# A change to a kernel

A Trainium2 kernel in raw Bass. Each change is traced through the code before it is run; then its result is given, and at the end why.

## The inputs

From the reference program:

~~~python
D_MODEL = 1024
BATCH = 1
SEQ = 256
DEPTH = 4
N_MIXERS = 3
BLOCK = 128
N_BUCKETS = 32
MAX_DISTANCE = 128
N_BIAS_CH = 16
DA_HEADS = 8
DA_QK_DIM = 64
DA_V_DIM = 2 * DA_QK_DIM
SB_HEADS = 16
SB_DIM = D_MODEL // SB_HEADS
SW_Q_HEADS = 16
SW_KV_HEADS = 4
SW_DIM = 64
SW_WINDOW = 128
D_FF = 2752
CONV_W = 3
EPS = 1e-6
NEG = -1e30
N_A = (DEPTH + 2) // 3
N_B = (DEPTH + 1) // 3
N_C = DEPTH // 3
DEPTH_2 = 1
PLE_DIM = 256
D_POOL = 512
POOL_WINDOWS = (2, 4, 8, 16)
N_POOL_GROUPS = len(POOL_WINDOWS)
POOL_GROUP = D_POOL // N_POOL_GROUPS
D_ATTN = D_MODEL - D_POOL
N_HEADS = 8
HEAD_DIM = D_ATTN // N_HEADS
MOBA_BLOCK = 256
MOBA_TOPK = 3
Q_CHUNK = 32
NUM_BUCKETS = 32
D_FF_2 = 2816
CONV_WIDTH = 3
D_IN = D_POOL + 3 * D_ATTN
_drawn_inputs = setup_inputs
def setup_inputs(seed=0):
    out = dict(first_inputs(seed))
    for name, value in second_inputs(seed + 1).items():
        if name != "x":
            out[name + "_2"] = value
    return out
def setup_inputs(seed=0):
    import zlib
    import numpy as np
    out = dict(_drawn_inputs(seed))
    spreads = {}
    factors = {'sw_sinks': 4.085, 'conv_b_2': 5.066}
    for name, (base, spread) in spreads.items():
        noise = np.random.default_rng([zlib.crc32(name.encode()), seed]).standard_normal(out[name].shape)
        drawn = base * np.exp(spread * noise) if base else spread * noise
        out[name] = __import__('jax').numpy.asarray(drawn.astype(out[name].dtype))
    for name, factor in factors.items():
        out[name] = (out[name] * factor).astype(out[name].dtype)
    return out
~~~

## The kernel

This version passes the check below. Parts that the changes do not touch are left out, as marked.

~~~python
from contextlib import ExitStack
import numpy as np
import concourse.bass as bass
import concourse.mybir as mybir
from concourse.alu_op_type import AluOpType as ALU
F32 = mybir.dt.float32
F32R = mybir.dt.float32r
ACT = mybir.ActivationFunctionType
P = 128
S = 256
QB = 128
D = 1024
DT = D // P
FT = 22
RING = 3
# ... lines 16 to 18 left out
CAUSAL = QB + S
# ... lines 20 to 41 left out
AHEAD = 5
HIGH = 4
# ... lines 44 to 61 left out
def build(nc, xT, w_std, params, consts, lam, onehot, tables, pT, out):
    ctx = ExitStack()
    with ctx:
        def sb(name, shape, dt=F32):
            return ctx.enter_context(nc.sbuf_tensor(name, shape, dt))
        def sem(name):
            return ctx.enter_context(nc.semaphore(name))
# ... lines 69 to 72 left out
        h_hi = sb("h_hi", [P, DT, S], F32R)
        h_lo = sb("h_lo", [P, DT, S], F32R)
        act_both = sb("act_both", [P, FT, 2, S], F32R)
        act_hi, act_lo = act_both[:, :, 0, :], act_both[:, :, 1, :]
# ... lines 77 to 79 left out
        ident, ones = cst[:, 0:P], cst[:, P:2 * P]
        neg_tri, neg_ones = cst[:, 2 * P:3 * P], cst[:, 3 * P:4 * P]
        proj = sb("proj", [P, 4, S])
        vtok = sb("vtok", [P, 2, S])
        tmp = sb("tmp", [P, 12, S])
        sq = sb("sq", [P, 2, 2 * S])
        acc = sb("acc", [P, 2 * S])
        rstd = sb("rstd", [P, S])
# ... lines 88 to 99 stand in the diff
        val_bank = banks[3:6]
        sc = banks[3:5]
        tp = banks[5:7]
        ov = banks[7]
# ... lines 104 to 107 left out
        used = sem("used")
        bank_free = sem("bank_free")
# ... lines 110 to 117 left out
        lam_dots = sem("lam_dots")
        lam_exp = sem("lam_exp")
        tile6_done = sem("tile6_done")
        x_part = sem("x_part")
# ... lines 122 to 134 stand in the diff
        raw_used = sem("raw_used")
        first_scaled = sem("first_scaled")
        hf_done = sem("hf_done")
        h_hi_done = sem("h_hi_done")
# ... lines 139 to 150 left out
        dve_step = sem("dve_step")
# ... lines 152 to 187 left out
        def param(name, k=0, width=1):
            at = PARAM[name] + k
            return par[:, bass.ds(at, width)] if not isinstance(at, int) else par[:, at:at + width]
# ... lines 191 to 196 left out
        def first_scaled_count(ffn, v):
            return 2 * ffn + v + 1
        def raw_count(app, k):
            return app * DT + k + 1
        def raw_engine(app, k):
            if app > 8:
                return int(k not in (1, 3, 5))
            return int(app == 0 or k >= 6 or (app % 2 and k % 2))
        def raw_lo_count(app, k):
            e = raw_engine(app, k)
            return sum(raw_engine(a, t) == e for a in range(app + 1) for t in range(DT if a < app else k + 1))
# ... lines 208 to 211 left out
        def slot_of(c0, k):
            return (c0 + k) % RING
        def weights_of(layer, c):
            return c + (DOWN - DT) * layer + (layer == 5)
        def weight_slot(layer, c):
            return weights_of(layer, c) % SLOTS
# ... lines 218 to 223 left out
        def is_one(name):
            return name in ("wo0", "wo1", "wo2", "wo3")
        SUMS = {}
        added = parts = 0
        for name, singles in ([("x", False)]
# ... lines 229 to 235 stand in the diff
            if is_single(name):
                return (j, j + 1), (0, S), j % 2
            if j < 3:
                return (2 * j, 2 * j + 2), (0, 2 * S), j % 2
            return (j + 3, j + 4), ((j - 3) * S, (j - 2) * S), 1
        def vec_copy(t):
            pair = (tmp[0:16, 0:2, :], tmp[0:16, 2:4, :], vtok[0:16, :, :])[t]
# ... lines 243 to 245 left out
        def _(sp):
# ... lines 247 to 266 left out
        def _(act):
            split = [1]
            def split_to(c):
                for n in range(split[0], min(c + 1, CHUNKS)):
                    if n >= SLOTS:
                        act.wait_ge(used, WEIGHTS[n - SLOTS] + 1)
                    act.wait_ge(arrived[n % RAW], n // RAW * 16 + 16)
                    act.copy(w_hi[:, n % SLOTS, :], w_raw[:, n % RAW, :]).then_inc(hi_ready, 1)
                    split[0] = n + 1
            def ahead(c, lead=RING):
                split_to(weights_of(layer, c) + lead)
# ... lines 278 to 287 stand in the diff
                if name == "down3":
                    act.activation(sq[:, n, S:2 * S], source, ACT.Square, scale=root_gain[:, a:a + 1])
                act.activation(sq[:, n, to:end], source, ACT.Square).then_inc(sq_ready, 1)
            chained = [0]
            def chain(ins):
# ... lines 293 to 302 stand in the diff
                act.activation(rstd[:, :], rstd[:, :], ACT.Exp, scale=-0.5).then_inc(rstd_done, 1)
                chain(act.activation(tmp[:, 0, :], ov[:, 0:S], ACT.Ln, bias=odd[:, 7:8], scale=1.0 / D))
                act.activation(tmp[:, 0, :], tmp[:, 0, :], ACT.Exp, scale=-0.5).then_inc(final_rstd, 1)
            def split_h(app):
                for k in range(DT):
                    act.wait_ge(hf_done, app * DT + k + 1)
                    if k < DT - 1:
                        act.wait_ge(raw_used, raw_count(app, k) - app)
                    else:
                        act.wait_ge(used, first_chunk[app] + 1)
                    act.copy(h_hi[:, k, :], hf[:, k, :]).then_inc(h_hi_done, 1)
            def raw_high(app, k):
                act.mul(h_hi[:, k, :], x[:, k, :], gain_of(app, k)).then_inc(raw_hi, 1)
# ... lines 316 to 318 left out
            def exps(s_half, slot, sink):
# ... lines 320 to 323 left out
                for m in range(2):
                    for qb, (a, b) in enumerate(((0, QB), (QB, CAUSAL))):
                        n = 2 * m + qb
                        last = act.activation(prob[:, slot, m, a:b], prob[:, slot, m, a:b], ACT.Exp,
                                              bias=small[:, slot, 1, n:n + 1],
                                              accum_out=small[:, slot, 2, n:n + 1])
                last.then_inc(exp_done, 1)
            def copy_probT(s_half, slot, maps):
                act.wait_ge(trans_done, s_half + 1)
                for m in range(maps):
                    last = act.copy(probT[:, slot, m, :], tp[m][:, 0:CAUSAL])
# ... lines 335 to 343 left out
            def head_rms(d_half, slot):
                act.wait_ge(head_stat, d_half + 1)
                act.activation(u_sb[:, 2 + slot, :], tp[1][:, 0:S], ACT.Ln, bias=odd[:, 7:8],
                               scale=1.0 / P).then_inc(head_rstd, 1)
# ... lines 348 to 394 left out
            for kind, c0, n in STAGES:
                if kind in ("da", "sb", "sw", "mix"):
# ... lines 397 to 485 left out
                    elif kind == "sb":
# ... lines 487 to 499 left out
                        def a_exps(b, slot):
                            act.wait_ge(cum_done, b + slot + 1)
                            bank = (sc, tp)[slot]
# ... lines 503 to 537 left out
                    else:
                        def evac_q(c, pair):
                            act.wait_ge(used, c + 1)
                            act.mul(proj[:, 2 * pair:2 * pair + 2, :].rearrange("p a b -> p (a b)"),
                                    pj[c % RING][:, :], 0.125).then_inc(bank_free, 1)
                        act.wait_ge(bank_free, RING + c0 + 1)
                        ahead(c0)
# ... lines 545 to 556 stand in the diff
                            if j < 6:
                                exps(s + 2, j % 2, j + 3)
                            if j in (1, 3):
                                evac_q(c0 + 4 + j // 2, j // 2)
                            mix_high(q, j)
                            if j < 4:
                                ahead(c0 + 3 + j, HIGH)
                        half += 8
                        s_half += 8
                elif kind == "wo":
                    name = f"wo{layer}"
                    last_bank = val_bank[slot_of(c0, 3)]
                    def squared(k):
                        if layer < 4:
                            if k == 3:
                                act.wait_ge(x_part, layer + 1)
                            else:
                                act.wait_ge(bank_free, RING + c0 + min(k, 3) + 1)
                            squares(name, k)
                            return
                        if k == 3:
                            act.wait_ge(tile6_done, layer + 1)
                        else:
                            act.wait_ge(used, c0 + min(k, 3) + 1)
                        (a, b), _, _ = sum_part(name, k)
# ... lines 582 to 594 stand in the diff
                    squared(1)
                    raw(2, 3)
                    if layer == 4:
                        ahead(c0 + 1, AHEAD)
                    squared(2)
# ... lines 600 to 621 stand in the diff
                elif kind == "up":
                    convs = 2 if ffn < 4 else 1
                    def half_step(j, c, slot):
                        act.wait_ge(used, c + 1)
                        act.wait_ge(act_free, j + ffn * FT + 1)
                        at = j * 8 + PARAM["conv"] + ffn * FT * 8
                        act.activation(cgate[:, slot, :], pj[slot][:, 0:S], ACT.Identity, bias=par[:, at + 3:at + 4],
                                       scale=par[:, at + 2:at + 3]).then_inc(conv_init, 2)
# ... lines 630 to 633 left out
                    def step(j, c, slot, split):
# ... lines 635 to 638 left out
                        act.wait_ge(used, c + 1)
                        act.wait_ge(act_free, n_ + 1)
                        for v in range(convs):
                            bank, to = ((pj, cgate), (val_bank, cval))[v]
# ... lines 643 to 645 left out
                            source = u_sb[:, v, :] if isinstance(j, int) and j == 0 else bank[slot][:, 0:S]
                            if isinstance(j, int) and j == 0:
                                act.wait_ge(first_scaled, first_scaled_count(ffn, v))
                            act.activation(to[:, slot, :], source, ACT.Identity,
                                           bias=col(3), scale=col(2)).then_inc(conv_init, 1)
# ... lines 651 to 694 left out
        def _(dve):
# ... lines 696 to 705 left out
            def ahead(c, lead=RING):
                split_to(weights_of(layer, c) + lead)
            def add_squares(name, j):
                n = sum_part(name, j)[2]
                total = acc[:, 0:S]
                dve.wait_ge(sq_ready, SUMS[name][1] + j + 1)
                if name == "down3":
                    total = acc[:, :]
                    terms = [(total, sq[:, n, :])]
                    before = j
                elif is_single(name):
                    terms = [(total, sq[:, n, 0:S])]
                    before = j
                else:
                    terms = [(total, sq[:, n, 0:S]), (total, sq[:, n, S:2 * S])]
                    before = max(2 * j - 1, 0)
                    if j == 0:
                        terms = [(sq[:, n, 0:S], sq[:, n, S:2 * S])]
                    elif j >= 3:
                        terms = [(total, sq[:, n, (j - 3) * S:(j - 2) * S])]
                        before = j + 2
                for k, (a, b) in enumerate(terms):
                    if SUMS[name][0] + before + k:
                        dve.wait_ge(acc_done, SUMS[name][0] + before + k)
                    if j == 0 and is_single(name):
                        dve.tensor_copy(total, b).then_inc(acc_done, 1)
                    else:
                        dve.tensor_tensor(total, a, b, ALU.add).then_inc(acc_done, 1)
# ... lines 734 to 745 left out
            def raw_low(app, k):
                dve.wait_ge(raw_hi, raw_count(app, k))
                dve.scalar_tensor_tensor(h_lo[:, k, :], x[:, k, :], gain_of(app, k), h_hi[:, k, :].bitcast(F32),
                                         ALU.mult, ALU.subtract).then_inc(raw_lo[1], 1)
# ... lines 750 to 755 left out
            def take_scores(half, s_half, turn, slot, sink):
# ... lines 757 to 759 left out
                for m in range(2):
                    table = (act_hi, act_lo)[m]
                    for qb, (a, b, keys) in enumerate(((0, QB, QB), (QB, CAUSAL, S))):
                        n = 2 * m + qb
                        bias = table[:, 8 + slot, keys - 1::-1].bitcast(F32)
                        last = dve.tensor_tensor_reduce(prob[:, slot, m, a:b], sc[m][:, a:b],
# ... lines 766 to 782 left out
            def divide(s_half, slot, sink, base, lam_col=None):
                dve.wait_ge(exp_done, s_half + 1)
                done = 0
                def step(ins):
                    nonlocal done
                    done += 1
                    ins.then_inc(dve_step, 1)
                    dve.wait_ge(dve_step, base + done)
# ... lines 791 to 794 left out
                if lam_col is None:
                    for m in range(2):
                        for qb, (a, b) in enumerate(spans):
                            n = 2 * m + qb
                            last = dve.tensor_scalar(prob[:, slot, m, a:b], prob[:, slot, m, a:b],
                                                     small[:, slot, 3, n:n + 1], None, ALU.mult)
                else:
                    step(dve.tensor_scalar(small[:, slot, 4, 0:2], small[:, slot, 3, 2:4], lam_col, None, ALU.mult))
                    for qb, (a, b) in enumerate(spans):
                        ins = dve.tensor_scalar(prob[:, slot, 1, a:b], prob[:, slot, 1, a:b],
                                                small[:, slot, 4, qb:qb + 1], None, ALU.mult)
                    step(ins)
                    for qb, (a, b) in enumerate(spans):
                        last = dve.scalar_tensor_tensor(prob[:, slot, 0, a:b], prob[:, slot, 0, a:b],
                                                        small[:, slot, 3, qb:qb + 1], prob[:, slot, 1, a:b],
# ... lines 810 to 819 stand in the diff
                    if k + 1 < DT:
# ... lines 821 to 828 stand in the diff
                                  ALU.subtract).then_inc(mix_lo, 1)
            def head_normed(d_half, slot, da_layer):
                dve.wait_ge(head_rstd, d_half * 2 + 2)
                dve.scalar_tensor_tensor(u_sb[:, slot, :], u_sb[:, slot, :], odd[:, 4 + da_layer:5 + da_layer],
                                         u_sb[:, 2 + slot, :], ALU.mult, ALU.mult).then_inc(head_norm, 1)
            def head_low(half, slot, tile):
                dve.wait_ge(mix_hi, half + 1)
                dve.tensor_tensor(act_lo[:, tile, :], u_sb[:, slot, :], act_hi[:, tile, :].bitcast(F32),
                                  ALU.subtract).then_inc(mix_lo, 1)
            dve.memset(rstd[:, :], 0.0).then_inc(idle_zero, 1)
# ... lines 839 to 841 left out
            dve.memset(odd[:, 6:7], EPS * EPS).then_inc(dve_step, 1)
            steps[0] += 1
            dve.memset(odd[:, 7:8], EPS).then_inc(dve_step, 1)
            steps[0] += 1
            def first_split(p):
                a, b = (k * 2 * P for k in FIRST_PARTS[p])
                dve.wait_ge(first_hi if p < 2 else hi_ready, p + 1 if p < 2 else 1)
                dve.tensor_tensor(w_lo[:, 0, a:b], w_raw[:, 0, a:b], w_hi[:, 0, a:b].bitcast(F32),
                                  ALU.subtract).then_inc(first_lo if p < 2 else lo_ready, 1)
# ... lines 851 to 866 left out
            def first_layer():
# ... lines 868 to 878 left out
                for l in range(2):
                    dve.tensor_tensor(odd[:, 2 * l:2 * l + 1], odd[:, 2 * l + 1:2 * l + 2], odd[:, 2 * l:2 * l + 1],
                                      ALU.subtract).then_inc(dve_step, 1)
                    dve.tensor_scalar(odd[:, 4 + l:5 + l], param("subln", l), 1.0 - lambda_init(3 * l), None,
                                      ALU.mult).then_inc(dve_step, 1)
                    steps[0] += 2
                wait_step()
                for l in range(2):
                    dve.tensor_scalar(odd[:, 2 * l:2 * l + 1], odd[:, 2 * l:2 * l + 1], -lambda_init(3 * l), None,
                                      ALU.add).then_inc(dve_step, 1)
# ... lines 889 to 900 stand in the diff
            prev = "x"
            for kind, c0, n in STAGES:
                if kind in ("da", "sb", "sw", "mix"):
                    groups = 2 if kind == "mix" else 4
                    normalise(app, SUMS[prev][2])
# ... lines 906 to 913 left out
                    if kind == "mix":
# ... lines 915 to 918 left out
                        for k in range(DT):
                            last = dve.scalar_tensor_tensor(x[:, k, :], x[:, k, :], param("final_norm", k),
                                                            tmp[:, 0, :], ALU.mult, ALU.mult)
                        last.then_inc(x_final, 1)
                    g0 = c0 + lead
                    if kind in ("da", "mix"):
# ... lines 925 to 929 left out
                        def group(i, more):
# ... lines 931 to 942 left out
                            if not more and not da:
                                dve.wait_ge(pool_hi, 4)
                                for g in range(4):
                                    bank = pj[slot_of(g0, g // 2 * 2)]
# ... lines 947 to 983 left out
                    elif kind == "sb":
                        def softplus(b, slot):
                            for m in range(2):
                                bank = (sc, tp)[slot]
# ... lines 988 to 1009 left out
                        for i in range(groups - 1):
                            group(i, True)
                        group(groups - 1, False)
                        half += 2 * groups
# ... lines 1014 to 1026 stand in the diff
                            if j < 5:
                                ahead(c0 + 3 + j)
                            if j < 6:
                                steps[0] += divide(s_half + j + 2, j % 2, True, steps[0])
                            mix_low(half + j, j)
                        half += 8
                        s_half += 8
                elif kind == "wo":
                    name = f"wo{layer}"
                    def added_to_x(k):
# ... lines 1037 to 1040 left out
                        else:
                            dve.wait_ge(used, c0 + min(k, 3) + 1)
                        (a, b), _, _ = sum_part(name, k)
                        xk = x[:, a:b, :].rearrange("p a b -> p (a b)")
                        bank = val_bank[slot_of(c0, 3)] if k == 4 else pj[slot_of(c0, k)]
# ... lines 1046 to 1048 left out
                    if layer == 4:
                        ahead(c0, AHEAD)
                    added_to_x(1)
                    added_to_x(2)
                    for j in range(3):
# ... lines 1054 to 1061 stand in the diff
                        add_squares(name, 3)
                        raw_low(app, 6)
                        add_squares(name, 4)
                        raw_low(app, 7)
                        ahead(c0, AHEAD)
# ... lines 1067 to 1074 stand in the diff
                elif kind == "up":
                    def half_step(j, c, slot):
                        at = j * 8 + PARAM["conv"] + ffn * FT * 8
                        dve.wait_ge(conv_init, (j + ffn * FT) * 2 + 2)
                        dve.scalar_tensor_tensor(cgate[:, slot, 1:S], pj[slot][:, 0:S - 1], par[:, at + 1:at + 2],
                                                 cgate[:, slot, 1:S], ALU.mult, ALU.add).then_inc(conv_part, 3)
                        dve.wait_ge(conv_part, (j + ffn * FT) * 3 + 3)
                        dve.scalar_tensor_tensor(cgate[:, slot, 2:S], pj[slot][:, 0:S - 2], par[:, at:at + 1],
                                                 cgate[:, slot, 2:S], ALU.mult, ALU.add).then_inc(bank_free, 1)
                        split_to(weights_of(layer, c) + low_up(j))
                        dve.wait_ge(gated, j + ffn * FT + 1)
                        dve.tensor_tensor(cval[0:HALF, slot, :], cgate[0:HALF, slot, :], cval[0:HALF, slot, :],
                                          ALU.mult).then_inc(prod_done, 1)
                    def step(j, c, slot, split):
# ... lines 1089 to 1091 left out
                        n_ = j + ffn * FT
                        convs = 2 if ffn < 4 else 1
                        at = j * 8 + (PARAM["conv"] + ffn * FT * 8) if ffn < 4 else j * 4 + PARAM["conv2"]
                        init = j * 2 + ffn * FT * 2 if ffn < 4 else j + 4 * FT * 2
                        part = j * 3 + ffn * FT * 3 if ffn < 4 else j * 2 + 4 * FT * 3
# ... lines 1097 to 1105 stand in the diff
                            to = (cgate, cval)[v]
                            return dve.scalar_tensor_tensor(
                                to[:, slot, lag:S], source(v)[:, 0:S - lag],
                                par[:, bass.ds(at + (4 * v + 2 - lag), 1)], to[:, slot, lag:S],
                                ALU.mult, ALU.add)
# ... lines 1111 to 1120 left out
                        if convs == 2:
                            dve.wait_ge(bank_free, c + (RING + 1))
                            dve.tensor_tensor(cval[:, slot, :], cgate[:, slot, :], cval[:, slot, :],
                                              ALU.mult).then_inc(prod_done, 1)
                        else:
                            dve.tensor_tensor(cval[:, slot, :], source(1), cgate[:, slot, :],
                                              ALU.mult).then_inc(bank_free, 1)
# ... lines 1128 to 1130 left out
                elif kind == "down":
                    name = f"down{layer}"
                    split_to(FIRST_WEIGHTS[c0] + AHEAD - 1)
                    for k in range(DT):
                        if layer < 4:
                            dve.wait_ge(used, c0 + k + 1)
# ... lines 1137 to 1145 left out
                        if layer == 4 and k == 3:
                            dve.wait_ge(p_hi, 1)
                            dve.tensor_tensor(h_lo[:, DT - 2:DT, :], u_sb[:, 0:2, :],
                                              h_hi[:, DT - 2:DT, :].bitcast(F32), ALU.subtract).then_inc(p_lo, 1)
                        if k < DT - 1:
                            split_to(down_weights(c0, k) + AHEAD)
                    if layer == 4:
                        dve.wait_ge(rstd_done, SUMS[name][2] + 1)
                        def low(k):
                            if k % 2:
                                dve.wait_ge(h_hi_done, app * DT + k)
# ... lines 1157 to 1163 stand in the diff
                    layer += 1
                else:
                    for m, (a, b) in enumerate(OUT_TILES):
                        k, t = a // 2, a % 2
                        both = tmp[:, a:b, :].rearrange("p a b -> p (a b)")
# ... lines 1169 to 1173 left out
                        dve.tensor_tensor(xk, xk, both, ALU.add).then_inc(out_ready, 1)
        @block.gpsimd
        def _(pool):
            def bias_dma(table, s, slot, pair, free=True):
                if free:
                    pool.wait_ge(scores_taken, s - 1)
                for m, to in enumerate((act_hi, act_lo)):
                    src = bass.AP(tensor=vec_dram, offset=pair * (2 * NVEC) + (table * 16 + m) * NVEC,
                                  ap=[[1, P], [1, S]])
                    pool.dma_start(to[:, 8 + slot, :].bitcast(F32), src).then_inc(bias_in[slot], 16)
            def low_odd(app, source):
                for k in range(1, DT, 2):
                    pool.wait_ge(h_hi_done, app * DT + k + 1)
                    pool.tensor_tensor(h_lo[:, k, :], source[:, k, :], h_hi[:, k, :].bitcast(F32),
                                       ALU.subtract).then_inc(h_lo_odd, 1)
            products = [0]
            def raw_low(app):
                for k in range(DT):
                    if raw_engine(app, k):
                        continue
                    pool.wait_ge(raw_hi, raw_count(app, k))
                    products[0] += 1
                    pool.tensor_scalar(proj[:, k % 4, :], x[:, k, :], gain_of(app, k), None, ALU.mult)\
                        .then_inc(xg_done, 1)
                    pool.wait_ge(xg_done, products[0])
                    pool.tensor_tensor(h_lo[:, k, :], proj[:, k % 4, :], h_hi[:, k, :].bitcast(F32),
                                       ALU.subtract).then_inc(raw_lo[0], 1)
# ... lines 1201 to 1300 left out
        def _(pe):
            def product(dst, weights, moving, start=True, stop=True, shared=False):
                for k, ((wh, wl), (xh, xl)) in enumerate(zip(weights, moving)):
                    first, last = start and k == 0, stop and k == len(weights) - 1
                    pe.matmul(dst, wh, xh, start=first, stop=False, skip_group_check=shared)
                    pe.matmul(dst, wh, xl, start=False, stop=False, skip_group_check=shared)
                    done = pe.matmul(dst, wl, xh, start=False, stop=last, skip_group_check=shared)
                return done
            def wide_product(bank, weights, moving, start, stop):
                for k, ((wh, wl), (xh, pair)) in enumerate(zip(weights, moving)):
                    pe.matmul(bank[:, 0:S], wl, xh, start=start and k == 0, stop=False, skip_group_check=True)
                    done = pe.matmul(bank[:, :], wh, pair, start=False, stop=stop and k == len(weights) - 1,
                                     skip_group_check=True)
                return done
            def chunk_ready(c):
                pe.wait_ge(lo_ready, weights_of(layer, c) + 1)
                pe.wait_ge(bank_free, c + 1)
            def w_tile(slot, k, width, at):
                a = k * width + at
                return w_hi[:, slot, a:a + P], w_lo[:, slot, a:a + P]
# ... lines 1321 to 1325 left out
            def first_outputs(app, sums, shared=True, raw=None):
                for k in range(DT):
# ... lines 1328 to 1333 left out
                    else:
                        pe.wait_ge(raw_hi, raw_count(app, k))
# ... lines 1336 to 1341 left out
                    if raw is None:
                        pe.wait_ge(h_lo_odd if k % 2 else h_lo_even, app * (DT // 2) + k // 2 + 1)
                    else:
                        pe.wait_ge(raw_lo[raw_engine(app, k)], raw_lo_count(app, k))
                    for n, (dst, operands) in enumerate(sums):
                        (wh, wl), (xh, xl), swap = operands(k)
                        a, b = (xl, wh) if swap else (wh, xl)
# ... lines 1349 to 1358 stand in the diff
                if raw == "x":
                    pe.wait_ge(first_lo, 1)
                    pe.wait_ge(bank_free, 1)
                else:
                    chunk_ready(c)
                slot = weight_slot(layer, c)
                first_outputs(app, [(dst, lambda k, t=t: (w_tile(slot, k, 2 * P, t * P), h_tile(k), False))
                                    for t, dst in enumerate(dsts)], shared, raw).then_inc(used, 1)
            def project(c, slot, app=None, raw=None):
# ... lines 1368 to 1371 left out
                weights = weight_slot(layer, c)
                outputs(weights, 0, pj[slot][:, 0:S])
                outputs(weights, 1, pj[slot][:, S:2 * S]).then_inc(used, 1)
            def project_part(c, tile, a, b):
                slot, bank = weight_slot(layer, c), pj[c % RING]
# ... lines 1377 to 1381 left out
                if tile and b == DT:
                    done.then_inc(used, 1)
# ... lines 1384 to 1401 left out
            def project_tokens(c, blocks=(0, 1)):
                slot, bank = weight_slot(layer, c), pj[c % RING]
# ... lines 1404 to 1408 left out
                if blocks[-1] == 1:
                    done.then_inc(used, 1)
# ... lines 1411 to 1413 left out
            def statistic(name):
                singles = is_single(name)
                width = 2 * S if name == "down3" else S
                added, parts, _ = SUMS[name]
                if name == "x":
                    pe.wait_ge(consts_in, 16)
                if is_one(name):
                    pe.wait_ge(acc_done, added + 7)
                    pe.matmul(ov[:, 0:S], ones, acc[:, 0:S], start=True, stop=True).then_inc(stat_done, 1)
                    return
                pe.wait_ge(acc_done, added + (7 if singles else 5))
                pe.matmul(ov[:, 0:width], ones, acc[:, 0:width], start=True, stop=False)
                for j in ((7,) if singles else (3, 4)):
                    _, (a, b), n = sum_part(name, j)
# ... lines 1428 to 1440 stand in the diff
                for m in range(2):
                    q = proj[64 * m:64 * m + 64, q_tile, :]
                    k = (u_sb[64 * m:64 * m + 64, -1 - k_tile, :] if k_tile < 0 else
                         proj[64 * m:64 * m + 64, k_tile, :])
# ... lines 1445 to 1453 left out
            def heads(half, slot, columns):
# ... lines 1455 to 1457 left out
                for m, a in enumerate(columns):
                    to = ov[n * m:n * m + n, :]
# ... lines 1460 to 1481 left out
            prev = "x"
            half = s_half = d_half = ffn = app = layer = 0
            for kind, c0, n in STAGES:
# ... lines 1485 to 1688 left out
                elif kind == "wo":
# ... lines 1690 to 1706 left out
                    chunk_ready(c0 + 3)
                    for t, dst in enumerate((pj[slot][:, 0:S], val_bank[slot][:, 0:S])):
                        done = out_part(c0 + 3, slot, t, 0, DT, dst, start=True)
                        if t == 0:
                            done.then_inc(tile6_done, 1)
# ... lines 1712 to 1725 stand in the diff
                    for k in range(2, n - 1):
                        up(c0 + k, k)
                    if layer < 4:
                        chunk_ready(c0 + n - 1)
                        outputs(weight_slot(layer, c0 + n - 1), 0, pj[slot_of(c0, n - 1)][:, 0:S]).then_inc(used, 1)
# ... lines 1731 to 1733 left out
                elif kind == "down":
# ... lines 1735 to 1738 left out
                    def down(f, a=0, b=FT):
# ... lines 1740 to 1742 left out
                        bank = pj[slot_of(c0, f)]
                        weights = [down_tile(f, k) for k in range(a, b)]
# ... lines 1745 to 1764 left out
                    prev = f"down{layer}"
# ... lines 1766 to 1836 left out
    for layer in range(4):
# ... lines 1838 to 1862 left out
    for layer in range(4):
# ... lines 1864 to 1869 left out
    for name, source in (("mix_pre", "g_mix_pre_2"), ("mix_post", "g_mix_post_2"),
                         ("ffn_pre", "g_ffn_pre_2"), ("ffn_post", "g_ffn_post_2")):
# ... lines 1872 to 1907 left out
~~~

## The check

Each version is built for the chip and then run in the instruction-level simulator with its race detector on. The run must end, and the outputs must be finite and agree with the reference within bounds. A version can fail by a data race, a semaphore race, a deadlock, NaN or inf, wrong values, a read of memory that it has not written, or a refusal by the build. The simulator fills memory that was never written with NaN and refuses most reads of bytes that still belong to an earlier tile.

## Change 1, to the kernel above

~~~diff
--- before.py
+++ after.py
@@ -88,12 +88,15 @@
         small = sb("small", [P, 2, 5, 4])
         odd = sb("odd", [P, 8])
         both_gains = sb("both_gains", [P, DT])
+        mixed_gains = sb("mixed_gains", [P, DT])
         root_gain = sb("root_gain", [P, DT])
         wait_mark = sb("wait_mark", [P, 2])
         u_sb = sb("u_sb", [P, 4, S])
         prob = tmp[:, 0:6, :].rearrange("p a b -> p (a b)").rearrange("p (h m c) -> p h m c", h=2, m=2)
         probT = tmp[:, 6:12, :].rearrange("p a b -> p (a b)").rearrange("p (h m c) -> p h m c", h=2, m=2)
         hf = tmp[:, 4:12, :]
+        mixed_hi, mixed_lo = act_hi[:, FT - DT:FT, :], act_lo[:, FT - DT:FT, :]
+        mix_rstd = acc[:, S:2 * S]
         cgate, cval = tmp[:, 0:3, :], tmp[:, 3:6, :]
         banks = [ctx.enter_context(nc.psum_tensor(f"bank{b}", [P, 2 * S], F32)) for b in range(8)]
         pj = banks[0:3]
@@ -122,13 +125,14 @@
         x_main = sem("x_main")
         chain_a = sem("chain_a")
         sq_ready = sem("sq_ready")
-        sq_taken = sem("sq_taken")
         acc_done = sem("acc_done")
         x_ready = sem("x_ready")
         stat_done = sem("stat_done")
         rstd_done = sem("rstd_done")
         final_rstd = sem("final_rstd")
         x_final = sem("x_final")
+        mixed_high = sem("mixed_high")
+        mixed_low = sem("mixed_low")
         raw_hi = sem("raw_hi")
         raw_lo = [sem(f"raw_lo{e}") for e in range(2)]
         xg_done = sem("xg_done")
@@ -229,7 +233,7 @@
                               + [(f"{k}{l}", k == "down") for l in range(4) for k in ("wo", "down")]
                               + [("wo4", False), ("res_a", False), ("down4", True)]):
             SUMS[name] = (added, parts, len(SUMS))
-            added, parts = added + (7 if singles else 0 if name == "res_a" else 7 if is_one(name) else 5), parts + (8 if singles else 5)
+            added, parts = added + (7 if singles else 3 if name == "res_a" else 7 if is_one(name) else 5), parts + (8 if singles else 5)
         def is_single(name):
             return name[0:4] == "down"
         def sum_part(name, j):
@@ -278,10 +282,7 @@
             def squares(name, j, source=None):
                 (a, b), (to, end), n = sum_part(name, j)
                 busy = max(j - 1, 0) if is_single(name) else (0, 0, 1, 3, 0)[j]
-                if name == "res_a":
-                    if j in (2, 3):
-                        act.wait_ge(sq_taken, j - 1)
-                elif busy:
+                if busy:
                     act.wait_ge(acc_done, SUMS[name][0] + busy)
                 if source is None:
                     source = x[:, a:b, :].rearrange("p a b -> p (a b)")
@@ -293,10 +294,10 @@
                 chained[0] += 1
                 ins.then_inc(chain_a, 1)
                 act.wait_ge(chain_a, chained[0])
-            def rms(norm):
+            def rms(norm, to=rstd[:, :]):
                 act.wait_ge(stat_done, norm + 1)
-                chain(act.activation(rstd[:, :], ov[:, 0:S], ACT.Ln, bias=odd[:, 7:8], scale=1.0 / D))
-                act.activation(rstd[:, :], rstd[:, :], ACT.Exp, scale=-0.5).then_inc(rstd_done, 1)
+                chain(act.activation(to, ov[:, 0:S], ACT.Ln, bias=odd[:, 7:8], scale=1.0 / D))
+                act.activation(to, to, ACT.Exp, scale=-0.5).then_inc(rstd_done, 1)
             def both_rms(norm):
                 act.wait_ge(stat_done, norm + 1)
                 chain(act.activation(rstd[:, :], ov[:, S:2 * S], ACT.Ln, bias=odd[:, 6:7], scale=1.0 / D))
@@ -545,12 +546,12 @@
                         act.wait_ge(used, c0 + 2)
                         act.copy(u_sb[:, 0:2, :].rearrange("p a b -> p (a b)"), pj[slot_of(c0, 1)][:, :])\
                            .then_inc(bank_free, 1)
+                        ahead(c0 + 2)
                         exps(s_half, 0, 1)
                         evac_v(c0 + 2, slot_of(c0, 2), None)
+                        ahead(c0 + 3)
                         exps(s_half + 1, 1, 2)
-                        ahead(c0 + 1)
                         evac_q(c0 + 3, 1)
-                        ahead(c0 + 2, HIGH)
                         for j in range(8):
                             q, s = half + j, s_half + j
                             copy_probT(s, j % 2, 2)
@@ -582,13 +583,15 @@
                         source = (last_bank[:, 0:S] if k == 4 else
                                   pj[slot_of(c0, k)][:, 0:(b - a) * S])
                         squares(name, k, source)
+                        for t in range(a, b):
+                            act.mul(mixed_hi[:, t, :], source[:, (t - a) * S:(t - a + 1) * S],
+                                    mixed_gains[:, t:t + 1]).then_inc(mixed_high, 1)
                         done = act.copy(tmp[:, a:b, :].rearrange("p a b -> p (a b)"), source)
                         if k != 3:
                             done.then_inc(bank_free, 1)
                     def raw(*tiles):
-                        if layer < 4:
-                            for k in tiles:
-                                raw_high(app, k)
+                        for k in tiles:
+                            raw_high(app, k)
                     ahead(c0, AHEAD)
                     squared(0)
                     raw(0, 1)
@@ -600,22 +603,20 @@
                     raw(4, 5)
                     if layer == 4:
                         ahead(c0 + 2, AHEAD)
-                    squared(3)
-                    raw(6)
-                    squared(4)
-                    raw(7)
-                    rms(SUMS[name][2])
-                    if layer == 4:
-                        for j in range(3):
-                            for k in range(*sum_part("res_a", j)[0]):
-                                act.wait_ge(x_ready, k + 1)
-                                raw_high(app, k)
+                        raw(6, 7)
+                        squared(3)
+                        squared(4)
+                        rms(SUMS[name][2], mix_rstd)
+                        for j in range(5):
+                            act.wait_ge(x_ready, sum_part("res_a", j)[0][1])
                             squares("res_a", j)
-                        for j in (3, 4):
-                            act.wait_ge(x_ready, j + 4)
-                            squares("res_a", j)
-                            raw_high(app, j + 3)
                         rms(SUMS["res_a"][2])
+                    else:
+                        squared(3)
+                        raw(6)
+                        squared(4)
+                        raw(7)
+                        rms(SUMS[name][2])
                     ahead(c0 + 1, AHEAD)
                     split_h(app)
                     app += 1
@@ -810,10 +811,10 @@
                                                         ALU.mult, ALU.add)
                 last.then_inc(probs_done, 1)
                 return done
-            def add_normed(gain, signal, after=None):
+            def add_normed(gain, factor, signal, after):
                 def scaled(k):
                     dve.scalar_tensor_tensor(tmp[:, k, :], tmp[:, k, :], param(gain, k),
-                                             rstd[:, :], ALU.mult, ALU.mult).then_inc(dve_step, 1)
+                                             factor, ALU.mult, ALU.mult).then_inc(dve_step, 1)
                     steps[0] += 1
                 scaled(0)
                 for k in range(DT):
@@ -821,8 +822,7 @@
                         scaled(k + 1)
                     dve.wait_ge(dve_step, steps[0] - (1 if k + 1 < DT else 0))
                     dve.tensor_tensor(x[:, k, :], x[:, k, :], tmp[:, k, :], ALU.add).then_inc(signal, 1)
-                    if after is not None:
-                        after(k)
+                    after(k)
             def mix_low(half, tile):
                 dve.wait_ge(mix_hi, half + 1)
                 dve.tensor_tensor(act_lo[:, tile, :], ov[:, 0:S], act_hi[:, tile, :].bitcast(F32),
@@ -889,12 +889,19 @@
                     steps[0] += 1
                 dve.tensor_tensor(both_gains[:, :], param("final_norm", 0, DT), param("mix_pre", 0, DT), ALU.mult)\
                    .then_inc(dve_step, 1)
-                steps[0] += 1
+                dve.tensor_tensor(mixed_gains[:, :], param("mix_post", 0, DT), param("ffn_pre", 0, DT), ALU.mult)\
+                   .then_inc(dve_step, 1)
+                steps[0] += 2
                 wait_step()
-            def raw_behind(k):
-                for t in (k - 1, k) if k == DT - 1 else (k - 1,):
-                    if t >= 0 and raw_engine(app, t):
-                        raw_low(app, t)
+            def low_of_mixed(c, k):
+                dve.wait_ge(mixed_high, k + 1)
+                dve.wait_ge(bank_free, RING + c + k // 2 + 1)
+                dve.scalar_tensor_tensor(mixed_lo[:, k, :], tmp[:, k, :], mixed_gains[:, k:k + 1],
+                                         mixed_hi[:, k, :].bitcast(F32), ALU.mult, ALU.subtract)\
+                   .then_inc(mixed_low, 1)
+            def sum_behind(k):
+                if k in (3, 5):
+                    add_squares("res_a", (k - 3) // 2)
             half = s_half = d_half = ffn = app = 0
             layer = 0
             da_layer = 0
@@ -1014,13 +1021,12 @@
                     else:
                         def take(j):
                             take_scores(half + j, s_half + j, (s_half + j) // 2, j % 2, j)
-                        ahead(c0)
+                        ahead(c0 + 1)
                         take(0)
+                        ahead(c0 + 2)
                         take(1)
                         steps[0] += divide(s_half, 0, True, steps[0])
-                        ahead(c0 + 1)
                         steps[0] += divide(s_half + 1, 1, True, steps[0])
-                        ahead(c0 + 2)
                         for j in range(8):
                             if j < 6:
                                 take(j + 2)
@@ -1054,8 +1060,13 @@
                         add_squares(name, j)
                         if layer < 4:
                             raw_low(app, 2 * j + 1)
-                        elif j:
-                            ahead(c0 + j, AHEAD)
+                        else:
+                            for k in (2 * j, 2 * j + 1):
+                                low_of_mixed(c0, k)
+                                if raw_engine(app, k):
+                                    raw_low(app, k)
+                            if j:
+                                ahead(c0 + j, AHEAD)
                     added_to_x(3)
                     added_to_x(4)
                     if layer < 4:
@@ -1067,8 +1078,13 @@
                         normalise(app, SUMS[name][2])
                         ahead(c0 + 1, AHEAD)
                     else:
+                        for k in (6, 7):
+                            raw_low(app, k)
+                        for k in (6, 7):
+                            low_of_mixed(c0, k)
+                        dve.wait_ge(raw_lo[0], raw_lo_count(app, 5))
                         dve.wait_ge(rstd_done, SUMS[name][2] + 1)
-                        add_normed("mix_post", x_ready, raw_behind)
+                        add_normed("mix_post", mix_rstd, x_ready, sum_behind)
                         normalise(app, SUMS["res_a"][2])
                         ahead(c0 + 1, AHEAD)
                     app += 1
@@ -1097,9 +1113,24 @@
                         first = isinstance(j, int) and j == 0
                         if first:
                             dve.wait_ge(used, c + 1)
-                            for v, bank in enumerate((pj, val_bank)):
-                                dve.tensor_tensor(u_sb[:, v, :], bank[slot][:, 0:S], rstd[:, :],
-                                                  ALU.mult).then_inc(first_scaled, 1)
+                            if layer == 4:
+                                for v, bank in enumerate((pj, val_bank)):
+                                    dve.tensor_tensor(u_sb[:, v, :], bank[slot][:, S:2 * S], mix_rstd,
+                                                      ALU.mult).then_inc(dve_step, 1)
+                                for v, bank in enumerate((pj, val_bank)):
+                                    dve.wait_ge(dve_step, steps[0] + v + 1)
+                                    dve.tensor_tensor(u_sb[:, v, :], bank[slot][:, 0:S], u_sb[:, v, :],
+                                                      ALU.add).then_inc(dve_step, 1)
+                                for v in range(2):
+                                    dve.wait_ge(dve_step, steps[0] + v + 3)
+                                    dve.tensor_tensor(u_sb[:, v, :], u_sb[:, v, :], rstd[:, :],
+                                                      ALU.mult).then_inc(first_scaled, 1)
+                                steps[0] += 4
+                                dve.wait_ge(first_scaled, first_scaled_count(ffn, 1))
+                            else:
+                                for v, bank in enumerate((pj, val_bank)):
+                                    dve.tensor_tensor(u_sb[:, v, :], bank[slot][:, 0:S], rstd[:, :],
+                                                      ALU.mult).then_inc(first_scaled, 1)
                         def source(v):
                             return u_sb[:, v, :] if first else (pj, val_bank)[v][slot][:, 0:S]
                         def tap(v, lag):
@@ -1157,7 +1188,7 @@
                                 dve.tensor_tensor(h_lo[:, k - 1, :], x[:, k - 1, :],
                                                   h_hi[:, k - 1, :].bitcast(F32),
                                                   ALU.subtract).then_inc(h_lo_even, 1)
-                        add_normed("ffn_post", hf_done, low)
+                        add_normed("ffn_post", rstd[:, :], hf_done, low)
                         split_to(CHUNKS)
                     else:
                         prev = name
@@ -1349,10 +1380,7 @@
                         done = pe.matmul(dst, a, b, start=False, stop=k == DT - 1, skip_group_check=shared)
                     if raw is not None and k < DT - 1:
                         done.then_inc(raw_used, 1)
-                    if raw == "res_a":
-                        for j in {1: (0,), 3: (1,), 5: (2, 3, 4)}.get(k, ()):
-                            square_sums(j)
-                    elif raw is not None and k == {"d": 1, "w": 2}.get(raw[0], 5):
+                    if raw is not None and k == {"d": 1, "w": 2}.get(raw[0], 5):
                         statistic(raw)
                 return done
             def pair(c, dsts, app, shared=True, raw=None):
@@ -1428,13 +1456,40 @@
                     pe.wait_ge(sq_ready, parts + j + 1)
                     done = pe.matmul(ov[:, 0:width], ones, sq[:, n, a:a + width], start=False, stop=j in (7, 4))
                 done.then_inc(stat_done, 1)
-            def square_sums(j):
-                (a, b), (to, end), n = sum_part("res_a", j)
-                pe.wait_ge(sq_ready, SUMS["res_a"][1] + j + 1)
-                for t in range(b - a):
-                    at = to + t * S
-                    done = pe.matmul(ov[:, 0:S], ones, sq[:, n, at:at + S], start=a + t == 0, stop=j == 4)
-                done.then_inc(stat_done if j == 4 else sq_taken, 1)
+            def two_parts(c, app):
+                chunk_ready(c)
+                slot, weights = slot_of(c, 0), weight_slot(layer, c)
+                dsts = (pj[slot], val_bank[slot])
+                added, parts, _ = SUMS["res_a"]
+                for k in range(DT):
+                    tiles = [w_tile(weights, k, 2 * P, t * P) for t in range(2)]
+                    pe.wait_ge(raw_hi, raw_count(app, k))
+                    for dst, (wh, wl) in zip(dsts, tiles):
+                        pe.matmul(dst[:, 0:S], wh, h_hi[:, k, :], start=k == 0, stop=False, skip_group_check=True)
+                        pe.matmul(dst[:, 0:S], wl, h_hi[:, k, :], start=False, stop=False, skip_group_check=True)
+                    pe.wait_ge(raw_lo[raw_engine(app, k)], raw_lo_count(app, k))
+                    for dst, (wh, wl) in zip(dsts, tiles):
+                        done = pe.matmul(dst[:, 0:S], wh, h_lo[:, k, :], start=False, stop=False, skip_group_check=True)
+                    if k < DT - 1:
+                        done.then_inc(raw_used, 1)
+                for k in range(DT):
+                    pe.wait_ge(mixed_low, k + 1)
+                    for t, dst in enumerate(dsts):
+                        done = product(dst[:, S:2 * S], [w_tile(weights, k, 2 * P, t * P)],
+                                       [(mixed_hi[:, k, :], mixed_lo[:, k, :])], False, k == DT - 1, shared=True)
+                    if k == 4:
+                        pe.wait_ge(acc_done, added + 3)
+                        pe.matmul(ov[:, 0:S], ones, acc[:, 0:S], start=True, stop=False)
+                        pe.wait_ge(sq_ready, parts + 3)
+                        for t in range(2):
+                            pe.matmul(ov[:, 0:S], ones, sq[:, 0, t * S:t * S + S], start=False, stop=False)
+                    if k == 6:
+                        for j in (3, 4):
+                            _, (a, b), m = sum_part("res_a", j)
+                            pe.wait_ge(sq_ready, parts + j + 1)
+                            last = pe.matmul(ov[:, 0:S], ones, sq[:, m, a:b], start=False, stop=j == 4)
+                        last.then_inc(stat_done, 1)
+                done.then_inc(used, 1)
             def scores(s_half, q_tile, k_tile):
                 if not isinstance(s_half, int) or s_half:
                     pe.wait_ge(scores_taken, s_half)
@@ -1712,14 +1767,15 @@
                     prev = f"wo{layer}"
                     if layer == 4:
                         statistic(prev)
-                        prev = "res_a"
                 elif kind == "up":
                     def up(c, k):
                         chunk_ready(c)
                         slot, weights = slot_of(c0, k), weight_slot(layer, c0 + k)
                         outputs(weights, 0, pj[slot][:, 0:S])
                         outputs(weights, 1, val_bank[slot][:, 0:S]).then_inc(used, 1)
-                    for k in range(2):
+                    if layer == 4:
+                        two_parts(c0, app)
+                    for k in range(layer // 4, 2):
                         slot = slot_of(c0, k)
                         pair(c0 + k, (pj[slot][:, 0:S], val_bank[slot][:, 0:S]), app, shared=False,
                              raw=None if k else prev)
~~~

### Trace

1. The hunks in order.
- Allocations: `mixed_gains` [P, 8]; views `mixed_hi`, `mixed_lo` (act tiles 14 to 21) and `mix_rstd` (`acc[:, S:2 * S]`).
- Semaphores: `sq_taken` goes, `mixed_high` and `mixed_low` come.
- `SUMS`: `res_a` now owns 3 `acc_done` counts.
- Scalar `squares`: the `sq_taken` wait goes. `rms` gets a destination.
- Scalar `sw`: weight splits move.
- Scalar `wo`, layer 4: `mixed_hi` is written from PSUM; raw tiles come from the x before the residual add; `res_a` squares follow.
- Vector: `add_normed` gets `factor`; `low_of_mixed` and `sum_behind` appear; `sw` splits move; the `wo` tail changes.
- Vector `up` step 0 combines two bank halves.
- Tensor: `square_sums` goes, `two_parts` comes; the layer 4 pair loop starts at 1.

2. `mixed_gains` is written beside `both_gains` by `dve.tensor_tensor(mixed_gains[:, :], param("mix_post", 0, DT), param("ffn_pre", 0, DT), ALU.mult)`. `steps[0] += 2` matches two increments, and `wait_step()` follows. Both parameter names are in the list at the end of the kernel. The tile has 32 bytes per partition.

3. Does `acc[:, S:2*S]` have another owner? Among the square sums, only `down3` takes `acc[:, :]`. Its statistic is read long before `wo4`. `wo4`, `res_a` and `down4` all use `acc[:, 0:S]`. The half therefore stays intact from the scalar Exp to step 0 of `up`.

4. The `res_a` sum.
- `sum_behind(3)` gives j=0, one add, `before` 0. `sum_behind(5)` gives j=1, two adds, `before` 1 and 2. The total is 3, as in `SUMS`, and the tensor engine waits `added + 3`.
- Scalar squares: j=0 goes to sq half 0 and waits `x_ready` 2. j=1 goes to half 1 and waits 4. j=2 reuses half 0 and waits `acc_done` added+1. j=3 reuses half 1 and waits added+3. j=4 fills the other columns of half 1.
- The tensor engine reads sq 0 (tiles 4, 5) at `parts + 3`, then parts 3 and 4. All eight tiles are counted once.
- Could this lock? The vector engine at k=3 needs square 0, which needs `x_ready` 2, signalled at k=1. At k=5 it needs square 1, which needs `x_ready` 4, signalled at k=3. No wait points forward.
- Old readers: sq half 1 and `acc` were read by `statistic("wo4")`, whose `stat_done` precedes `rms`, `rstd_done` and every `x_ready`. `ov` is restarted only after `acc_done` added+3, behind the scalar read of `ov`.

5. Raw tiles taken earlier. `squared(0)` in layer 4 waits `used` at c0+1, so the tensor engine is past every read of the old `h_hi` and `h_lo`. `raw(0, 1)` may then overwrite them.
- x is later overwritten by `add_normed`. Scalar reads end before `rms`, and the vector engine waits `rstd_done`. GpSimd reads x for k=1, 3, 5 only (app 9, `k not in (1, 3, 5)` is the vector side), and `dve.wait_ge(raw_lo[0], raw_lo_count(app, 5))` covers them. The vector engine's own low parts 0, 2, 4, 6, 7 come earlier on its queue, and `add_normed` waits `dve_step` on a later vector instruction before its first write to x.
- Counts: `raw_lo[1]` rises in the order 0, 2, 4, 6, 7, matching `raw_lo_count`. `raw_hi` rises in order 0 to 7.
- The GpSimd call of `raw_low` is left out. Its printed body waits only `raw_hi` and its own product, and it needs `raw_hi` 5 before the vector wait, which `raw(4, 5)` supplies.

6. `mixed_hi` and `mixed_lo`. The scalar multiply reads [P, S] of PSUM with a [P, 1] scale and writes SBUF in float32r, as `raw_high` writes; this is legal. For k=4, t=7, the column is `(t - a) * S` = 0 inside `last_bank[:, 0:S]`. `low_of_mixed` waits `bank_free` RING+c0+k//2+1. Tiles 0 and 1 use the increment of part 0; tiles 6 and 7 use the fourth, which part 4 gives after part 3's copy on the same queue. `tmp` is therefore written before it is read.
- Act tiles 14 to 21: `wo` reads the DT mixing tiles and the bias tables use 8 and 9. `up` writes tile 14 only in step 14, after `two_parts` has signalled `used`. Other uses inside the mix stage are left out; tensor reads there end before `used` c0+1.

7. Waits of the vector `wo` loop: j=0 needs squares 0, then `mixed_high` 1 and 2, `bank_free` and `raw_hi` 1, all produced by `squared(0)` and `raw(0, 1)`. j=2 needs part 2 and raw 4. The tail needs raw 6 and 7, issued before `squared(3)`, then part 4. In its squares of `wo4` the scalar engine waits back only on `acc_done` 1 and 3, given by j=0 and j=1. No cycle is found.

8. `two_parts`. c is c0_wo+4, so `chunk_ready` asks `bank_free` c0_wo+5, equal to RING+c0_wo+2: wo chunk 1, the bank's previous user, is drained. `val_bank` of the last wo chunk has slot c0_wo%3, one different from this one.
- Is the upper half ever started? Only k=0 on `[:, 0:S]` has `start`. The Trainium skill (PSUM) says that a first matmul clears the written bits of the whole 2 KiB bank on its quadrants. The first matmul into `[:, S:2*S]` therefore overwrites, and later ones add. No other start hits these banks before the vector reads.
- The lower half never gets `stop`, with `skip_group_check=True`. The same page says `last_mm` has no effect, so the data are complete.
- `raw_used` gets 7 increments, as `split_h` counts with `raw_count(app, k) - app`. k=7 waits `used`, at the end of the chunk. The mixed pass does not read `h_hi` or `h_lo`, so early re-use is safe.
- The wait at k=4 needs the vector adds, which depend on `statistic("wo4")`, earlier on this queue, and on `mixed_low`, not on this chunk. `stat_done` fires at k=6 and feeds the second `rms`.

9. Step 0 of `up`. `used` c+1 makes both halves final. Each of the three passes takes at most one PSUM input: bank times `mix_rstd`, bank plus `u_sb`, `u_sb` times `rstd`. Waits are steps+1, +2, then +3, +4, and `steps[0] += 4` matches. `first_scaled` for ffn 4 reaches 9 and 10; the scalar engine waits 9 and the vector engine 10. `rstd` was seen by `normalise` through `rstd_done`. Algebraically W(g·x) + mix_rstd·W(g·post·m), times rstd, equals the normalised projection, because the column scale commutes with W.

10. The moved `sw` splits. The scalar engine now reaches n=c0+5 before `exps(s_half)` and c0+6 before `exps(s_half + 1)`; the end, c0+6, equals the old `ahead(c0 + 2, HIGH)`. Could it wait on a raw slot held by the vector engine? That engine now splits to c0+4 before `take(0)` and c0+5 before `take(1)`, so for any RAW of at least 1 the freeing split is ahead of any dependence on the blocked `exps`. SLOTS is left out; with 4 or more the needed `used` is at most c0+2 for n=c0+5, already awaited, and c0+3 for n=c0+6, awaited by `evac_v`. AHEAD = 5 at the start of `wo` points to SLOTS above 4.

11. Leftovers: no printed `sq_taken` or `raw_behind` remains. Both `add_normed` calls pass four arguments. `range(layer // 4, 2)` is 1..1 in layer 4, with `raw=None`. `hf` overlaps `tmp[:, 4:12]`, but `normalise` waits the `rstd_done` of `res_a`, which follows `x_ready` 8 and so the last read of `tmp` in `add_normed`, and scalar and GpSimd do not read `tmp` between.

12. No fault stands. The riskiest new access is the accumulation into `[:, S:2*S]` without a start of its own, closed by the k=0 start on the same bank; next is the overwrite of x beside GpSimd, closed by the `raw_lo[0]` wait. What remains is the unseen use of act tiles 14 to 21 and the hidden SLOTS. The forecast is a pass.

Verdict before the run: it passes the check (chance of passing: 86 in 100).

### Result

The version passed the check. It also gave the right result on a Trainium2 chip.

## Why change 1 passed

A near version failed with a data race:

~~~text
RaceCondition: Single-core race (core 0)
WRITE(x) without proper synchronization with prior op READ(x) which is Pool instruction #426, but this WRITE is only synchronized with Pool instructions through #421.
Prior Instruction I-7068 :  PL TensorScalarPtr wait:S[raw_hi]>=74 out=[dt.float32@proj_set+256:[[1024, 128], [1, 256]]] in=[dt.float32@x_set+256:[[2048, 128], [1, 256]], dt.float32@par_set+89:[[998, 128], [1, 1]]] op0=AluOpType.mult reverse0=False op1=AluOpType.bypass reverse1=False apply_transpose=False is_tensor_scalar_addr=False is_scalar_tensor_tensor=False is_tensor_tensor_scan=False negate_second_output=False  update:S[xg_done]++1
[cut]
~~~

From that version to this one:

~~~diff
--- before.py
+++ after.py
@@ -1083,4 +1083,5 @@
                         for k in (6, 7):
                             low_of_mixed(c0, k)
+                        dve.wait_ge(raw_lo[0], raw_lo_count(app, 5))
                         dve.wait_ge(rstd_done, SUMS[name][2] + 1)
                         add_normed("mix_post", mix_rstd, x_ready, sum_behind)
~~~

The easiest place to break is the residual add over `x`. Layer 4 now calls `raw(...)` on the old `x`, so GpSimd multiplies tiles 1, 3 and 5 (`raw_engine` is 0 there for app 9) from `x`. `add_normed` then overwrites those tiles. Formerly `raw_high` waited `x_ready`, so these reads followed the write and needed no such guard.

Nothing else orders these GpSimd reads before the vector engine's writes to `x`; the message says the write is synchronised with Pool only through #421, short of #426. `rstd_done` traces back to `statistic("wo4")`, which the tensor engine issues before it waits on `raw_lo` in the first `up` chunk.

The near version differs only by lacking `dve.wait_ge(raw_lo[0], raw_lo_count(app, 5))`. Its message names I-7068, a Pool multiply waiting `raw_hi` 74 and reading `x_set+256`: `raw_count(9, 1)` is 74 and offset 256 is tile 1. The writer is not named. It is likely the `tensor_tensor` into `x[:, 1, :]`.

The wait asks for 39: 0 for app 0, 12 for the four odd apps 1 to 7, 24 for the four even apps 2 to 8, 3 for app 9. Only GpSimd raises `raw_lo[0]`, and each such subtract follows its product's `xg_done`, so all three reads are over. The rule, a cross-engine overwrite needs a wait that covers the reader's completion, comes from the message; the Trainium skill's overview says engines run in parallel and synchronise only through semaphores.

The trace in hindsight. The forecast was right. Step 5 decided it: it names GpSimd's reads of tiles 1, 3, 5 and closes them with the `raw_lo[0]` wait, which the near version's message confirms. Step 12 ranked this access second, behind a PSUM accumulation; the near run shows this one does fail when unguarded. Step 5 rested on a left-out GpSimd call, step 6 on unseen users of act tiles 14 to 21, step 10 on hidden SLOTS, RAW and the body of `evac_v`. The simulator pass settles these doubts for the check; the correct chip result is a separate run, and shows no more than that run.

To carry over. When reads of a buffer are moved ahead of its in-place update, list every engine that reads the old contents, and find for each a wait on the writer's side that counts that engine's last read.
